# A change to a kernel

A Trainium2 kernel in raw Bass. Each change is traced through the code before it is run; then its result is given, and at the end why.

## The inputs

From the reference program:

~~~python
D_MODEL = 1024
BATCH = 1
SEQ = 128
DEPTH = 2
DEC_BATCH = 1
DEC_SEQ = 256
PAST_LEN = 128
GRID_W = 64
N_MOD = 9
FFN_HIDDEN = 2816
NORM_EPS = 1e-6
GLA_HEADS = 6
GLA_DK = 32
GLA_DV = 64
GLA_QK = GLA_HEADS * GLA_DK
GLA_WIDTH = GLA_HEADS * GLA_DV
GLA_RANK = 16
GLA_TAU = 16.0
GLA_CHUNK = 64
GLA_COLS = 2 * GLA_QK + 2 * GLA_WIDTH + 2 * GLA_RANK
HY_WIDTH = 256
HY_BANDS = 16
HY_EMB = 1 + 2 * HY_BANDS
HY_HIDDEN = 64
HY_CONV_W = 3
HY_TARGET = 1e-2
HY_FAST = 0.3
HY_SLOW = 1.5
HY_COLS = 3 * HY_WIDTH
RW_HEADS = 6
RW_N = 64
RW_WIDTH = RW_HEADS * RW_N
RW_DECAY_RANK = 32
RW_AAA_RANK = 32
RW_GATE_RANK = 64
RW_LN_EPS = 64e-5
RW_COLS = 3 * RW_WIDTH + 2 * RW_DECAY_RANK + RW_AAA_RANK + RW_GATE_RANK
MIX_WIDTH = GLA_WIDTH + HY_WIDTH + RW_WIDTH
IN_COLS = GLA_COLS + HY_COLS + RW_COLS
kernel_name = 'hymba_gla_hyena_rwkv7_flow_backbone_step'
~~~

The reference program's inputs, by name, type and shape:

~~~text
x_prompt: float32 [1, 128, 1024]
x_sample: float32 [1, 256, 1024]
state_gla: float32 [1, 2, 2, 6, 32, 64]
state_rwkv: float32 [1, 2, 2, 6, 64, 64]
c: float32 [1, 1024]
c_ctx: float32 [1024]
ada_w: float32 [2, 1024, 9216]
ada_b: float32 [2, 9216]
ffn1_norm: float32 [2, 1024]
ffn1_w_in: float32 [2, 1024, 5632]
ffn1_w_out: float32 [2, 2816, 1024]
mix_norm: float32 [2, 1024]
mix_w_in: float32 [2, 1024, 3264]
mix_w_out: float32 [2, 1024, 1024]
gla_alpha_w2: float32 [2, 2, 16, 192]
gla_alpha_b: float32 [2, 2, 192]
gla_norm: float32 [2, 64]
hy_conv_w: float32 [2, 3, 768]
hy_conv_b: float32 [2, 768]
hy_w1: float32 [2, 33, 64]
hy_b1: float32 [2, 64]
hy_w2: float32 [2, 64, 64]
hy_b2: float32 [2, 64]
hy_freq: float32 [2, 2, 64]
hy_w3: float32 [2, 64, 512]
hy_bias: float32 [2, 256]
rw_mu: float32 [2, 1312]
rw_w0: float32 [2, 2, 384]
rw_w2: float32 [2, 2, 32, 384]
rw_a0: float32 [2, 384]
rw_a2: float32 [2, 32, 384]
rw_g2: float32 [2, 64, 384]
rw_k_k: float32 [2, 384]
rw_k_a: float32 [2, 384]
rw_r_k: float32 [2, 6, 64]
rw_ln_w: float32 [2, 384]
rw_ln_b: float32 [2, 384]
ffn2_norm: float32 [2, 1024]
ffn2_w_in: float32 [2, 1024, 5632]
ffn2_w_out: float32 [2, 2816, 1024]
final_norm: float32 [1024]
~~~

## The kernel

This version passes the check below. Parts that the changes do not touch are left out, as marked.

~~~python
import math
from contextlib import ExitStack
import numpy as np
import concourse.bass as bass
from concourse import mybir
D_MODEL, DEPTH, N_MOD, FFN = 1024, 2, 9, 2816
CTX, LAT, GRID_W = 128, 256, 64
TOK = CTX + LAT
KT = D_MODEL // 128
C = 64
NCH = TOK // C
PADT = TOK + 4
GLA_H, GLA_DK, GLA_DV, GLA_RANK, GLA_TAU = 6, 32, 64, 16, 16.0
# ... lines 14 to 16 left out
RW_H, RW_N = 6, 64
RW_W = RW_H * RW_N
NP = RW_H // 2
GLA_COLS = 2 * GLA_QK + 2 * GLA_W + 2 * GLA_RANK
HY_COLS = 3 * HY_W
# ... lines 22 to 26 left out
ADA_T = ADA_W // 128
# ... lines 28 to 32 left out
PAD_AT = (1, CTX + 3)
def chan_columns():
    at, cols = 0, {}
# ... lines 36 to 55 left out
class Steps:
    def __init__(self, names):
        self.names = names.split()
        self.at = 0
        assert len(set(self.names)) == len(self.names)
    def __getitem__(self, name):
        return self.names.index(name) + 1
    def step(self, name):
        assert self.names[self.at] == name, (self.names[self.at], name)
        self.at += 1
        return 1
def build(nc, x_in, cond, ada_w, ada_b, w1_in, w1_out, mix_in, mix_out, w2_in, w2_out, gains, final_gain, chan, lowrank_a,
# ... lines 68 to 73 left out
    def sb(scope, name, shape, dt=F32):
        names[0] += 1
        return scope.enter_context(nc.sbuf_tensor(f"{name}_{names[0]}", shape, dt))
    with stack:
# ... lines 78 to 92 left out
        PS = stack.enter_context(nc.psum_tensor("ps", [128, 8 * 512], F32))
# ... lines 94 to 96 left out
        def cst(name, lo=0, hi=None, p0=0, p1=128):
            a, b = CONST[name]
            return CST[p0:p1, a + lo:(b if hi is None else a + hi)]
        def bank(b, n=512, p0=0, p1=128):
            return PS[p0:p1, b * 512:b * 512 + n]
        def chn(name, k=0, p0=0, p1=128):
            return CHN[p0:p1, CH[name] + k:CH[name] + k + 1]
        def mm(out, lhsT, rhs, start=True, stop=True):
            return nc.tensor.matmul(out, lhsT, rhs, start=start, stop=stop)
# ... lines 106 to 115 left out
        class Ada:
# ... lines 117 to 126 left out
            def products(self, pe, n):
                for i in range(self.at, min(self.at + n, self.groups * KT)):
                    g, kt, u = i // KT, i % KT, i // (KT // 2)
# ... lines 130 to 137 left out
            def row(self, act, g):
                act.wait_ge(self.used, 2 * g + 2)
                nc.scalar.activation(self.ROW[:, g, :], bank(self.banks[g], ADA_W, 0, 2), ACT.Copy).then_inc(self.row_done, 1)
            def turn(self, pe, b):
                for g in range(self.groups):
                    pe.wait_ge(self.row_done, g + 1)
                    for t in range(ADA_T):
                        at = b * 512 + 2 * (g * ADA_T + t)
# ... lines 146 to 153 left out
        def first_stage(groups):
            load_done, cond_done, x_done, sq_done, acc_done, silu_done = SEMS[0:6]
            with ExitStack() as scope, nc.Block() as block:
# ... lines 157 to 191 left out
                def _(dve):
# ... lines 193 to 196 left out
                    for dt in range(1, KT):
                        dve.wait_ge(sq_done, dt + 1)
                        dve.wait_ge(acc_done, dt)
                        nc.vector.tensor_tensor(ACC[:, :], ACC[:, :], SQ[:, dt, :], ALU.add).then_inc(acc_done, 1)
# ... lines 201 to 212 left out
        def derived_parameters(dve, done):
# ... lines 214 to 216 left out
            nc.vector.tensor_scalar(DRV[:, 22:25], CHN[:, CH["k_a"]:CH["k_a"] + 3], -1.0, 1.0, ALU.mult, ALU.add).then_inc(done, 1)
        class Stream:
# ... lines 219 to 224 left out
            def load(self, sp, j, s, k, src, cols):
                if type(k) is not int or j + s * k >= 2:
                    sp.wait_ge(self.rest_ready, k * s + (j - 1))
                sp.dma_start(self.RAW[:, j % 2, 0:cols], src).then_inc(self.raw_full[j % 2], 16)
# ... lines 229 to 253 left out
        class Norm:
# ... lines 255 to 272 left out
            def sum(self, pe):
                pe.wait_ge(self.acc_done, KT - 1)
                mm(bank(7, TOK), cst("ones"), self.RSTD[:, :]).then_inc(self.sum_done, 1)
# ... lines 276 to 278 left out
            def heads(self, act, first_split=None):
# ... lines 280 to 289 left out
                for dt in range(KT):
# ... lines 291 to 293 left out
                    nc.scalar.activation(HHI[:, dt, :], self.SQ[:, dt, :], ACT.Copy).then_inc(self.head_done, 1)
            def normalise(self, dve, first_split=None):
# ... lines 296 to 300 left out
                def rest(dt):
# ... lines 302 to 318 left out
        def ffn_stage(lay, which, w_in, w_out, w_mixo):
# ... lines 320 to 325 left out
            with ExitStack() as scope, nc.Block() as block:
# ... lines 327 to 388 left out
                def _(dve):
# ... lines 390 to 434 left out
                    def add_next(k, slot):
# ... lines 436 to 438 left out
                        else:
                            dve.wait_ge(nsum_done, k)
                            nc.vector.tensor_tensor(NACC[:, :], NACC[:, :], NSQ[:, slot, :], ALU.add).then_inc(nsum_done, 1)
# ... lines 442 to 445 left out
                def _(pe):
# ... lines 447 to 457 left out
                    def in_pair(k, last):
                        for j in range(2):
# ... lines 460 to 462 left out
                            for t in range(2):
                                for kt in range(KT):
                                    if type(k) is int and k == 0 and j == 0 and t == 0:
                                        pe.wait_ge(N.rest_done, kt + 1)
# ... lines 467 to 487 left out
        def mix_in_stage(lay, P, PR):
            pb_done, pad_done = SEMS[11:13]
            with ExitStack() as scope, nc.Block() as block:
# ... lines 491 to 511 left out
                def _(act):
                    N.root(act)
                    N.heads(act, lambda: W.split_head(act, 0, 2, 0, 2048))
                    def body(j, k, permuted):
# ... lines 516 to 518 left out
                        for t in range(2):
# ... lines 520 to 523 left out
                            dst, src = row[:, PAD_AT[1]:PAD_AT[1] + LAT], ps[:, CTX:TOK]
                            if permuted:
                                dst = dst.rearrange("p (c r) -> p c r", r=LAT // GRID_W)
                                src = src.rearrange("p (r c) -> p c r", c=GRID_W)
# ... lines 528 to 542 left out
                def _(pe):
                    def body(j, k, permuted):
# ... lines 545 to 547 left out
                        for t in range(2):
                            for kt in range(KT):
                                if type(k) is int and k == 0 and j == 0 and t == 0:
                                    pe.wait_ge(N.rest_done, kt + 1)
# ... lines 552 to 556 left out
        CHUNKS = [(PAD_AT[0] - 1 if c < 2 else PAD_AT[1] - 1 - CTX) + C * c for c in range(NCH)]
# ... lines 558 to 561 left out
        def hyena_stage(lay, P):
# ... lines 563 to 568 left out
            with ExitStack() as scope, nc.Block() as block:
# ... lines 570 to 592 left out
                def _(pe):
# ... lines 594 to 628 left out
                    for ct in range(2):
                        for s, (a, b) in ((1, SEGS[0]), (0, SEGS[1])):
                            for i in range(4):
                                kt, q = i // 2, i % 2
# ... lines 633 to 636 left out
                def _(act):
# ... lines 638 to 649 left out
                    nc.scalar.activation(HHI[:, 3:5, :], OT[:, :, :], ACT.Copy).then_inc(act_done, AC.step("head"))
                @block.vector
                def _(dve):
# ... lines 653 to 670 left out
                    for i in (1, 2):
                        u = H[:, i - 1, :]
                        dve.wait_ge(pe_done, PE[f"h{i}"])
                        nc.vector.tensor_scalar(u, bank(i - 1, TOK, 0, HY_HID), chn("hy_b", i - 1, 0, HY_HID),
                                                chn("hy_f", i - 1, 0, HY_HID), ALU.add, ALU.mult).then_inc(dve_done, DV.step(f"a{i}"))
# ... lines 676 to 717 left out
                    nc.vector.tensor_tensor(HLO[:, 3:5, :], OT[:, :, :], HHI[:, 3:5, :].bitcast(F32), ALU.subtract)\
                        .then_inc(dve_done, DV.step("rest"))
# ... lines 720 to 727 left out
        def gla_stage(lay, P, PR, TG, AL):
# ... lines 729 to 736 left out
            with ExitStack() as scope, nc.Block() as block:
                K1 = sb(scope, "k_tile1", [64, W386])
                XB = sb(scope, "decay_in", [128, 4, W386])
                EX = sb(scope, "exp", [128, 4, W386])
                CU = sb(scope, "cum", [128, 4, W386])
# ... lines 742 to 748 left out
                TMP = sb(scope, "state_sum", [128, 2, 2, 2, GLA_DV])
                FIN = sb(scope, "final_state", [128, 2, 2, GLA_DV])
# ... lines 751 to 758 left out
                def _(sp):
# ... lines 760 to 763 left out
                    sp.dma_start(gla_out0[ds(lay, 1), :, :, :].rearrange("o p z v -> (o p) z v"), FIN[:, 0, :, :]).then_inc(load_done, 16)
                    sp.dma_start(gla_out1[ds(lay, 1), :, :, :].rearrange("o p z v -> (o p) z v"), FIN[0:64, 1, :, :]).then_inc(load_done, 16)
                    sp.wait_ge(load_done, 64)
                @block.tensor
                def _(pe):
# ... lines 769 to 773 left out
                    last.then_inc(pe_done, PE.step("decay"))
# ... lines 775 to 777 left out
                    last.then_inc(pe_done, PE.step("vt"))
# ... lines 779 to 784 left out
                    last.then_inc(pe_done, PE.step("kt"))
                    pe.wait_ge(act_done, AC["kt"])
                    for z in range(2):
                        for c in range(NCH):
                            e, tt = c % 2, c // 2
# ... lines 790 to 826 left out
                def _(act):
# ... lines 828 to 840 left out
                    act.wait_ge(pe_done, PE["vt"])
                    nc.scalar.activation(VT[:, :, :], PS[:, 4 * 512:7 * 512].rearrange("p (t c) -> p t c", t=3)[:, :, 0:GLA_W], ACT.Copy)\
                        .then_inc(act_done, AC.step("vt"))
                    act.wait_ge(pe_done, PE["kt"])
                    nc.scalar.activation(KTK[:, :, :, :].rearrange("p z t c -> p (z t) c"),
                                         PS[:, 0:6 * 256].rearrange("p (n c) -> p n c", c=256)[:, :, 0:GLA_QK], ACT.Copy)\
                        .then_inc(act_done, AC.step("kt"))
# ... lines 848 to 858 left out
                    for i in range(3):
                        act.wait_ge(dve_done, DV[f"out{i}"])
                        nc.scalar.activation(HHI[:, i, :], OT[:, i, :], ACT.Copy).then_inc(act_done, AC.step(f"head{i}"))
                @block.vector
                def _(dve):
                    nc.vector.tensor_copy(K1[:, :], P[64:128, T_QK1, 1:1 + W386]).then_inc(dve_done, DV.step("k1"))
                    dve.wait_ge(pe_done, PE["decay"])
# ... lines 866 to 896 left out
                    last.then_inc(dve_done, DV.step("zero"))
                    dve.wait_ge(dve_done, DV["zero"])
                    dve.wait_ge(pe_done, PE["upd"])
                    dve.wait_ge(load_done, 32)
                    for i in range(3):
# ... lines 902 to 909 left out
                        for t, n, _, _ in HALF:
                            for z, s, c in moves:
                                out = FIN[0:n, t, z, :] if s == 0 and i == 1 else SS[0:n, t, z, c + (1, -1)[z], :]
                                end = CHUNKS[c] + (C - 1, 0)[z]
# ... lines 914 to 945 left out
                    last.then_inc(dve_done, DV.step("og"))
                    def inverse(i):
                        nc.vector.reciprocal(SN[:, i, :], SN[:, i, :]).then_inc(dve_done, DV.step(f"rn{i}"))
                    def out(i):
                        dve.wait_ge(dve_done, DV[f"rn{i}"])
                        for a, b, at in sides:
                            last = nc.vector.tensor_tensor(OT[:, i, a:b], SN[:, i, a:b], SG[:, i, at:at + b - a], ALU.mult)
                        last.then_inc(dve_done, DV.step(f"out{i}"))
                    def rest(i):
                        dve.wait_ge(act_done, AC[f"head{i}"])
                        nc.vector.tensor_tensor(HLO[:, i, :], OT[:, i, :], HHI[:, i, :].bitcast(F32), ALU.subtract)\
                            .then_inc(dve_done, DV.step(f"rest{i}"))
# ... lines 958 to 963 left out
                    rest(0)
                    out(2)
                    rest(1)
                    rest(2)
            zero_semaphores()
        def rwkv_stage(lay, pr, PR, TG, AL, groups):
# ... lines 970 to 984 stand in the diff
                KX = sb(scope, "k_scaled", [128, TOK])
                KX2 = sb(scope, "square", [128, TOK])
                RS = sb(scope, "std", [128, TOK])
                AA = sb(scope, "a", [128, TOK])
                KM = sb(scope, "k_mod", [128, TOK])
                RK = sb(scope, "rk", [128, TOK])
# ... lines 991 to 993 left out
                CUM = sb(scope, "cum", [128, 2, TOK])
                E1 = sb(scope, "decay_incl", [128, 2, TOK])
                E2 = sb(scope, "decay_inv", [128, 2, TOK])
                E3 = sb(scope, "decay_excl", [128, 2, TOK])
                AR = sb(scope, "ar_identity", [128, 2, NCH, 3, C])
                BK = sb(scope, "bk", [128, 2, NCH, 2, C])
# ... lines 1000 to 1019 stand in the diff
                ada_first = lay * N_ADA + (ADA_FIRST + pr * groups)
                def half(e):
                    return slice(64 * e, 64 * e + 64)
                def chunks(t):
                    return [(z, s, ((t, 1 - t), (2 + t, 5 - t))[s][z]) for z in Z2 for s in Z2 if t < 2 or s == 1]
                def pchn(name, k=0):
                    return CHN[:, ds(pr + (CH[name] + k), 1)]
                def gram(e):
                    return PS[:, e * 1536:e * 1536 + 1536].rearrange("p (b x) -> p b x", x=512)[:, :, 0:384].rearrange("p b (k y) -> p b k y", y=192)
                def by_block(ap):
                    return ap.rearrange("p (b k) t -> p b k t", k=2)
                def put_u(copy, t, e):
                    for z in Z2:
                        cs = [c for zz, s, c in chunks(t) if zz == z]
                        n = len(cs)
                        src = PS[half(e), 512 + (2 * z + 2 - n) * 64:512 + (2 * z + 2) * 64].rearrange("p (n v) -> p n v", v=RW_N)
                        last = copy(UV[half(e), z, cs[0]:cs[-1] + 1:max(cs[-1] - cs[0], 1), e, :], src)
                    return last
                PROBS = [(c, e) for c in range(NCH) for e in Z2]
                @block.sync
                def _(sp):
                    sp.dma_start(ST[:, 0, 1:4:2, :], rw_s0[ds(lay * NP + pr, 1), :, :, :].rearrange("o p z v -> (o p) z v"))\
# ... lines 1042 to 1048 left out
                def _(pe):
                    pe.wait_ge(act_done, AC["w2"])
                    mm(bank(0, TOK), W2[0:32, :], TG[0:32, :])
                    mm(bank(1, TOK), W2[32:64, :], TG[32:64, :]).then_inc(pe_done, PE.step("loww"))
                    pe.wait_ge(dve_done, DV["a2"])
                    mm(bank(2, TOK), A2, AL[:, :])
                    mm(bank(3, TOK), W2[64:128, :], TG[64:128, :]).then_inc(pe_done, PE.step("low"))
                    pe.wait_ge(dve_done, DV["kx2"])
                    mm(bank(4, TOK), cst("heads"), KX2[:, :]).then_inc(pe_done, PE.step("kk"))
                    ADA.products(pe, 2)
                    pe.wait_ge(dve_done, DV["v"])
                    for c, e in PROBS:
                        last = mm(PS[half(1 - e), 3072 + c * C:3072 + c * C + C], RKV[:, 2, c * C:c * C + C],
                                  cst("ident", 64 * e, 64 * e + 64))
                    last.then_inc(pe_done, PE.step("vt"))
                    ADA.products(pe, 6)
                    if beside_gram == 2:
                        pe.wait_ge(act_done, AC["siga"])
                        ADA.products(pe, 8)
                    for z in Z2:
                        pe.wait_ge(dve_done, DV[f"ab{z}"])
                        if z == 0:
                            pe.wait_ge(act_done, AC["vt"])
                            pe.wait_ge(ADA.row_done, beside_gram)
                            pe.wait_ge(pool_done, PL["identity"])
                        else:
                            pe.wait_ge(dve_done, DV["mr0"])
# ... lines 1076 to 1135 stand in the diff
                    for t in range(4):
                        pe.wait_ge(dve_done, DV[f"st{t - 1}" if t else "s9_1"])
                        if t == 0:
                            pe.wait_ge(load_done, 16)
                        now = chunks(t)
# ... lines 1141 to 1149 stand in the diff
                        ADA.products(pe, 1)
                        pe.wait_ge(dve_done, DV[f"x{t}"])
                        for z, s, c in now:
                            m = 2 * z + s
                            for e in Z2:
                                last = mm(PS[half(e), 512 + m * 64:512 + m * 64 + 64], Y[half(e), z, c, :], XS[half(e), m, :])
                        last.then_inc(pe_done, PE.step(f"u{t}"))
                        ADA.products(pe, 1)
                        pe.wait_ge(dve_done, DV[f"u{t}"])
                        pe.wait_ge(act_done, AC[f"u{t}"])
                        if t < 3:
                            for z, s, c in now:
                                m = 2 * z + s
                                for e in Z2:
# ... lines 1164 to 1175 stand in the diff
                    pe.wait_ge(dve_done, DV["o"])
                    mm(bank(0, TOK), cst("heads"), O[:, :]).then_inc(pe_done, PE.step("mu"))
                    pe.wait_ge(act_done, AC["sq"])
                    mm(bank(1, TOK), cst("heads"), RK[:, :]).then_inc(pe_done, PE.step("var"))
                    ADA.turn(pe, 2)
                @block.gpsimd
                def _(pool):
# ... lines 1183 to 1197 stand in the diff
                    act.wait_ge(pe_done, PE["loww"])
                    for z in Z2:
                        last = nc.scalar.activation(SIG[:, z, :], bank(z, TOK), ACT.Sigmoid, bias=pchn("w0", 3 * z))
                    last.then_inc(act_done, AC.step("sigw"))
                    act.wait_ge(pe_done, PE["low"])
                    nc.scalar.activation(AA[:, :], bank(2, TOK), ACT.Sigmoid, bias=pchn("a0")).then_inc(act_done, AC.step("siga"))
                    act.wait_ge(dve_done, DV["kfloor"])
                    nc.scalar.activation(RS[:, :], RS[:, :], ACT.Sqrt).then_inc(act_done, AC.step("kstd"))
                    nc.scalar.activation(G2[:, :], bank(3, TOK), ACT.Copy).then_inc(act_done, AC.step("g"))
                    act.wait_ge(pe_done, PE["vt"])
                    act.wait_ge(pool_done, PL["identity"])
                    for z in Z2:
                        for e in Z2:
                            last = nc.scalar.activation(UV[half(1 - e), z, :, e, :],
                                                        bank(6, TOK)[half(1 - e)].rearrange("p (c v) -> p c v", v=RW_N), ACT.Copy)
                    last.then_inc(act_done, AC.step("vt"))
                    act.wait_ge(dve_done, DV["cum"])
                    nc.scalar.activation(E1[:, :, :], CUM[:, :, :], ACT.Exp, scale=-DECAY).then_inc(act_done, AC.step("e1"))
                    nc.scalar.activation(E2[:, :, :], CUM[:, :, :], ACT.Exp, scale=DECAY).then_inc(act_done, AC.step("e2"))
                    act.wait_ge(dve_done, DV["cx"])
                    nc.scalar.activation(E3[:, :, :], CX[:, :, :], ACT.Exp, scale=-DECAY).then_inc(act_done, AC.step("e3"))
# ... lines 1219 to 1245 stand in the diff
                        act.wait_ge(pe_done, PE[f"u{t}"])
                        put_u(nc.scalar.copy, t, 1).then_inc(act_done, AC.step(f"u{t}"))
                        if groups > 2 and t == 2:
                            ADA.row(act, 4)
                    act.wait_ge(pe_done, PE["o3"])
                    nc.scalar.activation(RS[:, :], bank(4, TOK), ACT.Copy).then_inc(act_done, AC.step("ob"))
                    if groups > 2:
                        ADA.row(act, groups - 1)
                    act.wait_ge(dve_done, DV["oc"])
                    nc.scalar.activation(RK[:, :], OC[:, :], ACT.Square).then_inc(act_done, AC.step("sq"))
                    act.wait_ge(pe_done, PE["var"])
                    nc.scalar.activation(RS[:, :], bank(1, TOK), ACT.Sqrt, scale=1.0 / RW_N, bias=cst_lneps).then_inc(act_done, AC.step("std"))
                    act.wait_ge(dve_done, DV["out"])
                    nc.scalar.activation(HHI[:, ds(pr + 5, 1), :].rearrange("p o t -> p (o t)"), OTU[:, :], ACT.Copy)\
                        .then_inc(act_done, AC.step("head"))
                @block.vector
                def _(dve):
                    def wait_own(name):
                        dve.wait_ge(dve_done, DV[name])
                    def tt(out, a, b, op, name):
                        return nc.vector.tensor_tensor(out, a, b, op).then_inc(dve_done, DV.step(name))
                    nc.vector.tensor_copy(A2, LRA[0:32, ds(pr * 128 + GLA_QK, 128)]).then_inc(dve_done, DV.step("a2"))
# ... lines 1268 to 1273 left out
                    nc.vector.tensor_scalar(KX[:, :], k, pchn("k_k"), None, ALU.mult).then_inc(dve_done, DV.step("kx"))
                    wait_own("kx")
                    tt(KX2[:, :], KX[:, :], KX[:, :], ALU.mult, "kx2")
                    mixed(0, "r")
                    dve.wait_ge(pe_done, PE["kk"])
                    nc.vector.tensor_scalar(RS[:, :], bank(4, TOK), 1e-24, None, ALU.max).then_inc(dve_done, DV.step("kfloor"))
                    wait_own("r")
                    mixed(2, "v")
                    dve.wait_ge(act_done, AC["sigw"])
                    nc.vector.tensor_tensor_scan(CUM[:, 0, :], cst("scan", 0, TOK), SIG[:, 0, :], 0.0, ALU.mult, ALU.add)
                    nc.vector.tensor_tensor_scan(CUM[:, 1, ::-1], cst("scan", TOK, 2 * TOK)[:, ::-1], SIG[:, 1, ::-1], 0.0, ALU.mult, ALU.add)\
                        .then_inc(dve_done, DV.step("cum"))
                    wait_own("cum")
                    tt(CX[:, :, :], CUM[:, :, :], SIG[:, :, :], ALU.subtract, "cx")
                    dve.wait_ge(act_done, AC["kstd"])
                    nc.vector.reciprocal(RS[:, :], RS[:, :]).then_inc(dve_done, DV.step("kinv"))
                    wait_own("kinv")
                    tt(KK[:, :], KX[:, :], RS[:, :], ALU.mult, "kk")
                    nc.vector.tensor_scalar(KM[:, :], AA[:, :], pchn("k_a"), DRV[:, ds(pr + 22, 1)], ALU.mult, ALU.add)\
                        .then_inc(dve_done, DV.step("kt"))
                    wait_own("kt")
                    nc.vector.scalar_tensor_tensor(BN[:, :], KK[:, :], -1.0, AA[:, :], ALU.mult, ALU.mult).then_inc(dve_done, DV.step("bn"))
                    wait_own("kt")
                    tt(KM[:, :], k, KM[:, :], ALU.mult, "km")
                    wait_own("km")
                    nc.vector.scalar_tensor_tensor(RK[:, :], r, pchn("r_k"), KM[:, :], ALU.mult, ALU.mult).then_inc(dve_done, DV.step("rk"))
                    dve.wait_ge(act_done, AC["e3"])
                    def ch(ap):
                        return ap.rearrange("p (c t) -> p c t", t=C)
                    for z in Z2:
                        nc.vector.tensor_tensor(AR[:, z, :, 0, :], ch(KK[:, :]), ch(E3[:, z, :]), ALU.mult)
                        nc.vector.tensor_tensor(AR[:, z, :, 1, :], ch(r), ch(E1[:, z, :]), ALU.mult)
                        for e in Z2:
                            h = half(e)
                            nc.vector.tensor_tensor(BK[h, z, :, e, :], ch(BN[h, :]), ch(E2[h, z, :]), ALU.mult)
                            last = nc.vector.tensor_tensor(BK[h, z, :, 1 - e, :], ch(KM[h, :]), ch(E2[h, z, :]), ALU.mult)
                        last.then_inc(dve_done, DV.step(f"ab{z}"))
                    nc.vector.memset(ST[:, 0, 0:4:2, :], 0.0).then_inc(dve_done, DV.step("st_init"))
                    def mask(name, w):
                        return cst(name, w * C, w * C + C).unsqueeze(1).to_broadcast([128, NCH, C])
# ... lines 1314 to 1361 stand in the diff
                            tt(Y[:, z, :, :], XQ[:, z, :, 1, :], ch(bank(4 * z + 2, TOK)), ALU.add, f"s{i}_{z}")
                    for t in range(4):
                        now = chunks(t)
                        ms = slice(0, 4) if t < 2 else slice(1, 4, 2)
                        dve.wait_ge(pe_done, PE[f"x{t}"])
                        nc.vector.tensor_copy(XS[:, ms, :], bank(0, 256).rearrange("p (m v) -> p m v", v=64)[:, ms, :])\
                            .then_inc(dve_done, DV.step(f"x{t}"))
                        if t == 0:
                            dve.wait_ge(pe_done, PE["bonus"])
                            tt(BON[:, :], bank(2, TOK), v, ALU.mult, "bon")
                            wait_own("bon")
                            nc.vector.scalar_tensor_tensor(BON[:, :], BON[:, :], pchn("ln_b"), G2[:, :], ALU.add, ALU.mult)\
                                .then_inc(dve_done, DV.step("bl"))
                            wait_own("bl")
                            nc.vector.tensor_scalar(G2[:, :], G2[:, :], pchn("ln_w"), None, ALU.mult).then_inc(dve_done, DV.step("gw"))
                        dve.wait_ge(pe_done, PE[f"u{t}"])
                        put_u(nc.vector.tensor_copy, t, 0).then_inc(dve_done, DV.step(f"u{t}"))
                        if t == 3:
                            break
# ... lines 1381 to 1396 stand in the diff
                    nc.vector.scalar_tensor_tensor(OC[:, :], bank(0, TOK), -1.0 / RW_N, O[:, :], ALU.mult, ALU.add).then_inc(dve_done, DV.step("oc"))
                    wait_own("oc")
                    tt(O[:, :], OC[:, :], G2[:, :], ALU.mult, "og")
                    dve.wait_ge(act_done, AC["std"])
                    nc.vector.reciprocal(RS[:, :], RS[:, :]).then_inc(dve_done, DV.step("rinv"))
                    wait_own("rinv")
                    tt(OC[:, :], O[:, :], RS[:, :], ALU.mult, "on")
                    wait_own("on")
                    nc.vector.tensor_tensor(OTU[:, 0:CTX], OC[:, 0:CTX], BON[:, 0:CTX], ALU.add)
                    grid = "p (c r) -> p c r"
                    nc.vector.tensor_tensor(OTU[:, CTX:TOK].rearrange("p (r c) -> p c r", c=GRID_W),
                                            OC[:, CTX:TOK].rearrange(grid, c=GRID_W), BON[:, CTX:TOK].rearrange(grid, c=GRID_W), ALU.add)\
# ... lines 1409 to 1412 left out
                    tt(HLO[h].rearrange("p o t -> p (o t)"), OTU[:, :], HHI[h].rearrange("p o t -> p (o t)").bitcast(F32), ALU.subtract, "rest")
# ... lines 1414 to 1468 left out
    before = (t[:, None] < t[None, :], t[:, None] > t[None, :])
# ... lines 1470 to 1513 left out
def kernel(x_prompt, x_sample, state_gla, state_rwkv, c, c_ctx, ada_w, ada_b, ffn1_norm, ffn1_w_in, ffn1_w_out, mix_norm, mix_w_in,
# ... lines 1515 to 1529 left out
        both = np.stack([g.reshape(L, D_MODEL, FT, 128), u.reshape(L, D_MODEL, FT, 128)], 3)
# ... lines 1531 to 1542 left out
    rk, wl, al, gl = np.split(w[:, :, GLA_COLS + HY_COLS:], np.cumsum([3 * RW_W, 64, 32]), axis=2)
# ... lines 1544 to 1611 left out
~~~

## The check

Each version is built for the chip and then run in the instruction-level simulator with its race detector on. The run must end, and the outputs must be finite and agree with the reference within bounds. A version can fail by a data race, a semaphore race, a deadlock, NaN or inf, wrong values, a read of memory that it has not written, or a refusal by the build. The simulator fills memory that was never written with NaN and refuses most reads of bytes that still belong to an earlier tile.

## Change 1, to the kernel above

~~~diff
--- before.py
+++ after.py
@@ -970,15 +970,14 @@
             load_done, pe_done, act_done, dve_done, pool_done = SEMS[0:5]
             Z2 = range(2)
             inv = [f"s{i}_{z}" for i in range(1, 10) for z in Z2]
-            PE = Steps("loww low kk vt gram0 gram1 " + " ".join(inv) + " " +
+            PE = Steps("loww low kk vt gram0 nat0 gram1 nat1 " + " ".join(inv) + " " +
                        "x0 bonus u0 s0 o0 " + " ".join(f"x{t} u{t} s{t} o{t}" for t in (1, 2)) + " x3 u3 o3 mu var")
-            AC = Steps("w2 sigw siga kstd g vt e1 e2 e3 bd0 bt0 bd1 bt1 " + " ".join(f"s{i}_{z}" for i in (1, 2, 3, 5, 6) for z in Z2) +
+            AC = Steps("w2 sigw siga kstd g vt e1 e2 e3 bt0 bt1 " + " ".join(f"s{i}_{z}" for i in (1, 2, 3, 5, 6) for z in Z2) +
                        " u0 u1 u2 u3 ob sq std head")
-            DV = Steps("a2 k_s k kx kx2 r_s r kfloor v_s v cum cx kinv kk kt bn km rk ab0 ab1 st_init d0 mr0 q0 d1 mr1 q1 " +
-                       " ".join(f"s{i}_{z}" for i in ("1", "2t", "2", "3") for z in Z2) +
-                       " s4b_0 s4b_1 s4_0 s4_1 " + " ".join(f"s{i}_{z}" for i in (6, 7, 8, 9) for z in Z2) +
-                       " x0 bon bl gw u0 t0 st0 " + " ".join(f"x{t} u{t} t{t} st{t}" for t in (1, 2)) + " x3 u3 o oc og rinv on out rest")
-            PL = Steps("identity zero et0 et1")
+            DV = Steps("a2 k_s k kx kx2 r_s r kfloor v_s v cum cx kinv kk kt bn km rk ab0 ab1 st_init t0 mr0 d0 q0 t1 mr1 d1 q1 " +
+                       " ".join(f"s{i}_{z}" for i in (1, 2, 3, 4, 7, 8, 9) for z in Z2) +
+                       " x0 bon bl gw u0 sum0 st0 " + " ".join(f"x{t} u{t} sum{t} st{t}" for t in (1, 2)) + " x3 u3 o oc og rinv on out rest")
+            PL = Steps("identity decay")
             DECAY = math.exp(-0.5)
             with ExitStack() as scope, nc.Block() as block:
                 RKV = sb(scope, "rkv", [128, 3, TOK])
@@ -1000,20 +999,19 @@
                 MR = sb(scope, "gram", [128, 2, NCH, 2, 2 * C])
                 BT = sb(scope, "bk_tok", [128, 2, NCH, 2, RW_N])
                 XQ = sb(scope, "power_and_q", [128, 2, NCH, 2, C])
-                BD = [sb(scope, f"diag_{i}", [128, 2, NCH, 128]) for i in range(5)]
                 UV = sb(scope, "uv", [128, 2, NCH, 2, RW_N])
                 ST = sb(scope, "state_t", [128, 2, 4, RW_N])
+                DEC = sb(scope, "chunk_decay", [128, 4, 4])
                 CX, O, OC, OTU = SIG, KX, KX2, RK
                 W2, A2 = MR[:, 0, 0, 0, :], MR[0:32, 0, 0, 1, :]
                 XS, TMP = (BK[:, z, 0:2, :, :].rearrange("p c x t -> p (c x) t") for z in Z2)
-                FIN = BK[:, 0, 2, :, :]
+                FIN = ST[:, 0, 0:4:2, :]
                 KK, BN = KX, AA
                 def by_chunk(buf):
                     return buf[:, :, :].rearrange("p z (c t) -> p z c t", t=C)
                 D, D2, D4, Y = by_chunk(CX), by_chunk(E2), by_chunk(E3), by_chunk(CUM)
                 ET, GS = by_chunk(RKV), D4
-                BT1, BD1, BD2, BT2, BET = BD
-                BD4, BT4, BD8, BQ, BEX = BT1, BD1, BD2, BT1, BD1
+                D8, EX = D2, D
                 SH, SHT = (E[:, :, :].rearrange("p z t -> p (z t)")[:, 0:W386] for E in (E3, E2))
                 ADA = Ada(scope, SEMS[5:10], 2, [7, 2, 7, 0, 6, 7] if groups > 2 else [7, 7])
                 beside_gram = 2 if groups > 2 else 1
@@ -1076,60 +1074,65 @@
                             pe.wait_ge(act_done, AC["bt0"])
                         for c, e in PROBS:
                             at = (3 * e + c // 2) * 512 + (c % 2) * 192
-                            mm(PS[:, at:at + 192], BK[half(e), z, c, :, :].rearrange("p x t -> p (x t)"),
-                               AR[half(e), z, c, :, :].rearrange("p x t -> p (x t)"))
+                            last = mm(PS[:, at:at + 192], BK[half(e), z, c, :, :].rearrange("p x t -> p (x t)"),
+                                      AR[half(e), z, c, :, :].rearrange("p x t -> p (x t)"))
+                        last.then_inc(pe_done, PE.step(f"gram{z}"))
+                        if z:
+                            pe.wait_ge(dve_done, DV["d0"])
+                        for c, e in PROBS:
                             last = mm(bank(6, TOK, 64 * e, 64 * e + 64)[:, c * C:c * C + C], AR[half(e), z, c, 0, :], BK[half(e), z, c, e, :])
-                        last.then_inc(pe_done, PE.step(f"gram{z}"))
+                        last.then_inc(pe_done, PE.step(f"nat{z}"))
                         ADA.products(pe, 6 if z else 2)
                     pe.wait_ge(ADA.row_done, beside_gram + 1)
                     def each(z, b, lhsT, rhs):
-                        for c in range(NCH):
-                            last = mm(PS[:, b * 512 + c * C:b * 512 + c * C + C], lhsT[:, z, c, :], rhs(c))
+                        for c, e in PROBS:
+                            last = mm(PS[half(e), b * 512 + c * C:b * 512 + c * C + C], lhsT(c, e), rhs(c, e))
                         return last
                     def q_of(z):
-                        return lambda c: XQ[:, z, c, 1, :]
+                        return lambda c, e: XQ[half(e), z, c, 1, :]
                     def t_of(z):
-                        return lambda c: XQ[:, z, c, 0, :]
+                        return lambda c, e: XQ[half(e), z, c, 0, :]
                     def of(buf, z):
-                        return lambda c: buf[:, z, c, :]
+                        return lambda c, e: buf[half(e), z, c, :]
+                    def eye(c, e):
+                        return cst("istack", 0, None, 64 * e, 64 * e + 64)
                     for z in Z2:
-                        pe.wait_ge(act_done, AC[f"bd{z}"])
-                        pe.wait_ge(dve_done, DV["mr1"])
+                        pe.wait_ge(dve_done, DV["q1"] if z else DV["mr1"])
                         pe.wait_ge(act_done, AC["bt1"])
-                        each(z, 4 * z + 2, BT1, of(D, z))
-                        each(z, 4 * z + 3, BD1, t_of(z)).then_inc(pe_done, PE.step(f"s1_{z}"))
+                        each(z, 4 * z + 2, t_of(z), of(D, z))
+                        each(z, 4 * z + 3, of(D, z), t_of(z)).then_inc(pe_done, PE.step(f"s1_{z}"))
                     for z in Z2:
                         pe.wait_ge(dve_done, DV[f"s1_{z}"])
                         pe.wait_ge(act_done, AC[f"s1_{z}"])
-                        for c in range(NCH):
-                            mm(PS[:, 2048 * z + c * 128:2048 * z + c * 128 + 128], BD2[:, z, c, :], XQ[:, z, c, :, :].rearrange("p x t -> p (x t)"))
-                        each(z, 4 * z + 2, BT2, of(D2, z)).then_inc(pe_done, PE.step(f"s2_{z}"))
+                        for c, e in PROBS:
+                            mm(PS[half(e), 2048 * z + c * 128:2048 * z + c * 128 + 128], D2[half(e), z, c, :],
+                               XQ[half(e), z, c, :, :].rearrange("p x t -> p (x t)"))
+                        each(z, 4 * z + 2, t_of(z), of(D2, z)).then_inc(pe_done, PE.step(f"s2_{z}"))
                     for z in Z2:
                         pe.wait_ge(dve_done, DV[f"s2_{z}"])
                         pe.wait_ge(act_done, AC[f"s2_{z}"])
-                        each(z, 4 * z + 3, BD4, q_of(z))
-                        each(z, 4 * z + 2, BT4, of(D4, z)).then_inc(pe_done, PE.step(f"s3_{z}"))
+                        each(z, 4 * z + 3, of(D4, z), q_of(z))
+                        each(z, 4 * z + 2, t_of(z), of(D4, z)).then_inc(pe_done, PE.step(f"s3_{z}"))
                         ADA.products(pe, 2)
                     for z in Z2:
                         pe.wait_ge(dve_done, DV[f"s3_{z}"])
                         pe.wait_ge(act_done, AC[f"s3_{z}"])
-                        each(z, 4 * z + 3, BD8, q_of(z)).then_inc(pe_done, PE.step(f"s4_{z}"))
+                        each(z, 4 * z + 3, of(D8, z), q_of(z)).then_inc(pe_done, PE.step(f"s4_{z}"))
                         ADA.products(pe, 1)
                     for z in Z2:
-                        pe.wait_ge(dve_done, DV[f"s4b_{z}"])
-                        each(z, 4 * z + 2, BQ, lambda c: cst("istack")).then_inc(pe_done, PE.step(f"s5_{z}"))
+                        pe.wait_ge(dve_done, DV[f"s4_{z}"])
+                        each(z, 4 * z + 2, q_of(z), eye).then_inc(pe_done, PE.step(f"s5_{z}"))
                         ADA.products(pe, 1)
                     for z in Z2:
                         pe.wait_ge(act_done, AC[f"s5_{z}"])
-                        pe.wait_ge(dve_done, DV[f"s4_{z}"])
-                        pe.wait_ge(pool_done, PL[f"et{z}"])
-                        each(z, 4 * z + 3, BET, of(GS, z)).then_inc(pe_done, PE.step(f"s6_{z}"))
+                        each(z, 4 * z + 3, of(ET, z), of(GS, z)).then_inc(pe_done, PE.step(f"s6_{z}"))
                     for i in (7, 8, 9):
                         for z in Z2:
                             if i == 7:
                                 pe.wait_ge(act_done, AC[f"s6_{z}"])
-                            pe.wait_ge(dve_done, DV[f"s{i - 1}_{z}"])
-                            each(z, 4 * z + 2, BEX, q_of(z) if i == 7 else of(Y, z)).then_inc(pe_done, PE.step(f"s{i}_{z}"))
+                            else:
+                                pe.wait_ge(dve_done, DV[f"s{i - 1}_{z}"])
+                            each(z, 4 * z + 2, of(EX, z), q_of(z) if i == 7 else of(Y, z)).then_inc(pe_done, PE.step(f"s{i}_{z}"))
                     if groups > 2:
                         pe.wait_ge(ADA.row_done, 4)
                     pe.wait_ge(act_done, AC["vt"])
@@ -1141,9 +1144,11 @@
                         for z, s, c in now:
                             m = 2 * z + s
                             for e in Z2:
-                                out = PS[half(e), m * 64:m * 64 + 64]
-                                mm(out, AR[half(e), z, c, 0, :], ST[half(e), t % 2, m, :], True, False)
-                                last = mm(out, MR[:, z, c, e, 0:C], UV[:, z, c, e, :], False, True)
+                                mm(PS[half(e), m * 64:m * 64 + 64], AR[half(e), z, c, 0, :], ST[half(e), t % 2, m, :], (z, s, c) == now[0], False)
+                        for z, s, c in now:
+                            m = 2 * z + s
+                            for e in Z2:
+                                last = mm(PS[half(e), m * 64:m * 64 + 64], MR[:, z, c, e, 0:C], UV[:, z, c, e, :], False, (z, s, c) == now[-1])
                         last.then_inc(pe_done, PE.step(f"x{t}"))
                         if t == 0:
                             mm(bank(2, TOK), cst("heads"), RK[:, :]).then_inc(pe_done, PE.step("bonus"))
@@ -1164,12 +1169,16 @@
                                     last = mm(PS[half(e), 2560 + m * 64:2560 + m * 64 + 64], BT[:, z, c, e, :], UV[:, z, c, e, :])
                             last.then_inc(pe_done, PE.step(f"s{t}"))
                             ADA.products(pe, 1)
+                        ends = [[(s, c) for zz, s, c in now if zz == z] for z in Z2]
+                        for z, s, c in now:
+                            for e in Z2:
+                                mm(bank(3 + z, TOK, 64 * e, 64 * e + 64)[:, c * C:c * C + C], UV[:, z, c, e, :], MR[:, z, c, e, C:2 * C],
+                                   (s, c) == ends[z][0], False)
                         for z, s, c in now:
                             m = 2 * z + s
                             for e in Z2:
-                                out = bank(3 + z, TOK, 64 * e, 64 * e + 64)[:, c * C:c * C + C]
-                                mm(out, UV[:, z, c, e, :], MR[:, z, c, e, C:2 * C], True, False)
-                                last = mm(out, ST[half(e), t % 2, m, :], AR[half(e), z, c, 1, :], False, True)
+                                last = mm(bank(3 + z, TOK, 64 * e, 64 * e + 64)[:, c * C:c * C + C], ST[half(e), t % 2, m, :],
+                                          AR[half(e), z, c, 1, :], False, (s, c) == ends[z][-1])
                         last.then_inc(pe_done, PE.step(f"o{t}"))
                         ADA.products(pe, 1)
                     ADA.products(pe, 48)
@@ -1183,15 +1192,13 @@
                     for z in Z2:
                         nc.gpsimd.tensor_copy(AR[:, z, :, 2, :], cst("istack").unsqueeze(1).to_broadcast([128, NCH, C]))
                     nc.gpsimd.memset(UV[:, :, :, :, :].rearrange("p z c e v -> p (z c e v)"), 0.0).then_inc(pool_done, PL.step("identity"))
-                    for buf in BD:
-                        last = nc.gpsimd.memset(buf[:, :, :, :].rearrange("p z c t -> p (z c t)"), 0.0)
-                    last.then_inc(pool_done, PL.step("zero"))
-                    pool.wait_ge(pool_done, PL["zero"])
-                    for z in Z2:
-                        pool.wait_ge(dve_done, DV[f"mr{z}"])
-                        for e in Z2:
-                            last = nc.gpsimd.tensor_copy(BET[half(e), z, :, 64 * e:64 * e + 64], ET[half(e), z, :, :])
-                        last.then_inc(pool_done, PL.step(f"et{z}"))
+                    pool.wait_ge(act_done, AC["e1"])
+                    starts = E1[:, 1, 0:TOK:C]
+                    ends = E1[:, 0, C - 1:TOK:C]
+                    nc.gpsimd.tensor_copy(DEC[:, 0:2, 0], ends[:, 0:2])
+                    nc.gpsimd.tensor_copy(DEC[:, 0:4, 1], ends[:, 2:6])
+                    nc.gpsimd.tensor_copy(DEC[:, 0:2, 2], starts[:, 1::-1])
+                    nc.gpsimd.tensor_copy(DEC[:, 0:4, 3], starts[:, 5:1:-1]).then_inc(pool_done, PL.step("decay"))
                 @block.scalar
                 def _(act):
                     nc.scalar.activation(W2, LRW[:, ds(pr * 128, 128)], ACT.Copy).then_inc(act_done, AC.step("w2"))
@@ -1219,27 +1226,16 @@
                     for g in range(beside_gram):
                         ADA.row(act, g)
                     for z in Z2:
-                        act.wait_ge(pool_done, PL["zero"])
-                        act.wait_ge(dve_done, DV[f"d{z}"])
-                        for buf, src in ((BD1, D[:, z, :, :]), (BT1, XQ[:, z, :, 0, :])):
-                            for e in Z2:
-                                last = nc.scalar.activation(buf[half(e), z, :, 64 * e:64 * e + 64], src[half(e)], ACT.Copy)
-                        last.then_inc(act_done, AC.step(f"bd{z}"))
-                        act.wait_ge(dve_done, DV[f"mr{z}"])
+                        act.wait_ge(pe_done, PE[f"gram{z}"])
                         for e in Z2:
                             last = nc.scalar.activation(by_block(BT[:, z, :, e, :]), gram(e)[:, :, :, 128:192], ACT.Copy)
                         last.then_inc(act_done, AC.step(f"bt{z}"))
                     ADA.row(act, beside_gram)
-                    for i, diag, plain, b in ((1, BD2, D2, 2), (2, BD4, D4, 2), (3, BD8, None, 2), (5, None, GS, 2), (6, BEX, None, 3)):
+                    for i, dst, b in ((1, D2, 2), (2, D4, 2), (3, D8, 2), (5, GS, 2), (6, EX, 3)):
                         for z in Z2:
                             act.wait_ge(pe_done, PE[f"s{i}_{z}"])
-                            src = bank(4 * z + b, TOK).rearrange("p (c t) -> p c t", t=C)
-                            if diag is not None:
-                                for e in range(1 if i == 6 else 2):
-                                    last = nc.scalar.activation(diag[half(e), z, :, 64 * e:64 * e + 64], src[half(e)], ACT.Copy)
-                            if plain is not None:
-                                last = nc.scalar.activation(plain[:, z, :, :], src, ACT.Copy)
-                            last.then_inc(act_done, AC.step(f"s{i}_{z}"))
+                            nc.scalar.activation(dst[:, z, :, :], bank(4 * z + b, TOK).rearrange("p (c t) -> p c t", t=C), ACT.Copy)\
+                                .then_inc(act_done, AC.step(f"s{i}_{z}"))
                     if groups > 2:
                         ADA.row(act, 3)
                     for t in range(4):
@@ -1314,48 +1310,33 @@
                     wait_own("st_init")
                     for z in Z2:
                         dve.wait_ge(pe_done, PE[f"gram{z}"])
-                        nc.vector.tensor_tensor(D[:, z, :, :], ch(bank(6, TOK)), mask("diag", z), ALU.mult)
                         for e in Z2:
                             last = nc.vector.tensor_tensor(by_block(XQ[half(e), z, :, 0, :]), gram(e)[half(e), :, :, 0:C],
                                                            by_block(mask("diag", 1 - z)[half(e)]), ALU.mult)
-                        last.then_inc(dve_done, DV.step(f"d{z}"))
+                        last.then_inc(dve_done, DV.step(f"t{z}"))
                         for e in Z2:
                             nc.vector.tensor_tensor(by_block(ET[half(e), z, :, :]), gram(e)[half(e), :, :, 0:C],
                                                     by_block(mask("off", 1 - z)[half(e)]), ALU.mult)
                             causal = cst("causal", z * 128, z * 128 + 128).unsqueeze(1).to_broadcast([128, NCH, 128])
                             last = nc.vector.tensor_tensor(by_block(MR[:, z, :, e, :]), gram(e)[:, :, :, 0:128], by_block(causal), ALU.mult)
                         last.then_inc(dve_done, DV.step(f"mr{z}"))
-                        wait_own(f"d{z}")
+                        dve.wait_ge(pe_done, PE[f"nat{z}"])
+                        tt(D[:, z, :, :], ch(bank(6, TOK)), mask("diag", z), ALU.mult, f"d{z}")
+                        wait_own(f"t{z}")
                         tt(XQ[:, z, :, 1, :], XQ[:, z, :, 0, :], cst("istack").unsqueeze(1).to_broadcast([128, NCH, C]), ALU.add, f"q{z}")
                     wait_own("q1")
                     for z in Z2:
                         dve.wait_ge(pe_done, PE[f"s1_{z}"])
-                        src = ch(bank(4 * z + 3, TOK))
-                        for e in Z2:
-                            nc.vector.tensor_copy(BT2[half(e), z, :, 64 * e:64 * e + 64], src[half(e)])
-                        nc.vector.tensor_copy(XQ[:, z, :, 0, :], src).then_inc(dve_done, DV.step(f"s1_{z}"))
+                        nc.vector.tensor_copy(XQ[:, z, :, 0, :], ch(bank(4 * z + 3, TOK))).then_inc(dve_done, DV.step(f"s1_{z}"))
                     t4 = [PS[:, 2048 * z:2048 * z + 768].rearrange("p (c x t) -> p c x t", x=2, t=C) for z in Z2]
-                    for z in Z2:
-                        dve.wait_ge(pe_done, PE[f"s2_{z}"])
-                        for e in Z2:
-                            last = nc.vector.tensor_copy(BT4[half(e), z, :, 64 * e:64 * e + 64], t4[z][half(e), :, 0, :])
-                        last.then_inc(dve_done, DV.step(f"s2t_{z}"))
                     for i in (2, 3, 4):
                         for z in Z2:
                             dve.wait_ge(pe_done, PE[f"s{i}_{z}"])
-                            new = t4[z][:, :, 1, :] if i == 2 else ch(bank(4 * z + 3, TOK))
-                            if i == 4:
-                                for e in Z2:
-                                    last = nc.vector.tensor_tensor(BQ[half(e), z, :, 64 * e:64 * e + 64], XQ[half(e), z, :, 1, :], new[half(e)], ALU.add)
-                                last.then_inc(dve_done, DV.step(f"s4b_{z}"))
-                                continue
-                            tt(XQ[:, z, :, 1, :], XQ[:, z, :, 1, :], new, ALU.add, f"s{i}_{z}")
-                    for z in Z2:
-                        wait_own(f"s4b_{z}")
-                        tt(XQ[:, z, :, 1, :], XQ[:, z, :, 1, :], ch(bank(4 * z + 3, TOK)), ALU.add, f"s4_{z}")
-                    for z in Z2:
-                        dve.wait_ge(pe_done, PE[f"s6_{z}"])
-                        nc.vector.tensor_copy(BEX[64:128, z, :, 64:128], ch(bank(4 * z + 3, TOK))[64:128]).then_inc(dve_done, DV.step(f"s6_{z}"))
+                            if i == 2:
+                                nc.vector.tensor_copy(XQ[:, z, :, 0, :], t4[z][:, :, 0, :])
+                            else:
+                                wait_own(f"s{i - 1}_{z}")
+                            tt(XQ[:, z, :, 1, :], XQ[:, z, :, 1, :], t4[z][:, :, 1, :] if i == 2 else ch(bank(4 * z + 3, TOK)), ALU.add, f"s{i}_{z}")
                     for i in (7, 8, 9):
                         for z in Z2:
                             dve.wait_ge(pe_done, PE[f"s{i}_{z}"])
@@ -1381,16 +1362,13 @@
                         dve.wait_ge(pe_done, PE[f"s{t}"])
                         if t == 0:
                             dve.wait_ge(load_done, 16)
-                        tt(TMP[:, ms, :], bank(5, 256).rearrange("p (m v) -> p m v", v=64)[:, ms, :], ST[:, t % 2, ms, :], ALU.add, f"t{t}")
-                        wait_own(f"t{t}")
+                        tt(TMP[:, ms, :], bank(5, 256).rearrange("p (m v) -> p m v", v=64)[:, ms, :], ST[:, t % 2, ms, :], ALU.add, f"sum{t}")
+                        wait_own(f"sum{t}")
                         if t:
                             dve.wait_ge(pe_done, PE[f"o{t - 1}"])
-                        for z, s, c in now:
-                            m = 2 * z + s
-                            out = FIN[:, z, :] if s == 0 and t == 1 else ST[:, (t + 1) % 2, m, :]
-                            end = c * C + (C - 1, 0)[z]
-                            last = nc.vector.tensor_scalar(out, TMP[:, m, :], E1[:, z, end:end + 1], None, ALU.mult)
-                        last.then_inc(dve_done, DV.step(f"st{t}"))
+                        else:
+                            dve.wait_ge(pool_done, PL["decay"])
+                        tt(ST[:, (t + 1) % 2, ms, :], TMP[:, ms, :], DEC[:, t, ms].unsqueeze(2).to_broadcast([128, len(now), RW_N]), ALU.mult, f"st{t}")
                     dve.wait_ge(act_done, AC["ob"])
                     tt(O[:, :], bank(3, TOK), RS[:, :], ALU.add, "o")
                     dve.wait_ge(pe_done, PE["mu"])
~~~

### Trace

1. Hunks in order.
- Step lists: PE gains `nat0 nat1`. AC loses `bd0 bd1`. DV becomes `t0 mr0 d0 q0 t1 mr1 d1 q1`, plain `s1..s4 s7..s9`, and `sum{t}`. PL becomes `identity decay`.
- Buffers: the five `BD` tiles go. `DEC` [128,4,4] is added. `FIN` moves to `ST[:, 0, 0:4:2, :]`. `D8` is D2 and `EX` is D.
- PE: the gram (banks 0-5) signals before the bank 6 products. `each` uses 64-row halves. x{t} and o{t} open one group per bank and half.
- Pool: diagonal work goes; four decay copies from E1 arrive.
- ACT: `bt{z}` waits on `PE[f"gram{z}"]`; the inversion copies are plain.
- DVE: `t{z}` is signalled first and bank 6 is read after `nat{z}`. The inversion is shorter. The state update is one broadcast multiply.

2. Do the step names match issue order? DVE issues t0, mr0, d0, q0, t1, mr1, d1, q1, then s1_0, s1_1, s2_0 and so on, then s7 to s9: the DV list. PE issues gram0, nat0, gram1, nat1, s1_0: the PE list. ACT issues bt0, bt1, then stages 1, 2, 3, 5, 6. The asserts in `step` hold, and `sum0` no longer clashes with `t0`.

3. Is DEC right? It is read as `DEC[:, t, ms]`, so its axes are t and m. For m=0, c=t: `ends[:, 0:2]`. For m=1, c=2+t: `ends[:, 2:6]`. For m=2, c=1-t: `starts[:, 1::-1]` gives 1, 0. For m=3, c=5-t: `starts[:, 5:1:-1]` gives 5, 4, 3, 2. `ends` takes columns 63, 127, ..., 383 and `starts` 0, 64, ..., 320. At t=2, `ms` is slice(1,4,2): two entries, as `len(now)`. Rows 2 and 3 of m=0 and m=2 are unwritten, and no read touches them. Pool waits for `AC["e1"]`; DVE waits for `PL["decay"]` at t=0. Pool touches SBUF only, so the operands are legal.

4. State slots. t=0 writes ST slot 1; t=1 writes slot 0, all four m, after `PE["o0"]`; t=2 writes slot 1, m=1 and 3, after `o1`. Thus slot 0, m=0 and 2, holds the s=0 result from t=1 on, where `FIN` points. The waits before the FIN store are left out.

5. Accumulation in x{t}. Bank 0, t=0: `now[0]` is (0,0,0); each e starts once on its own two quadrants. Other first products meet clear bits and overwrite; the MR products then add. At t=2, `now` is (0,1,4), (1,1,3), and the first again starts. The Trainium skill's PSUM page states that `first_mm` clears bits, not data, over the bank and the quadrants written. In o{t}, banks 3 and 4 therefore keep earlier chunks when a new t starts, and every new chunk gets its UV product before its ST product. The values hold.

6. The inversion. s1: lhsT T gives T.T·D = D² in bank 4z+2, and lhsT D gives T² in 4z+3. s2: D2 against `[T2, Q]` writes columns c*128 in banks 4z and 4z+1, and no chunk crosses column 512. s3 gives T⁴Q and D⁸; s4 uses D8; s5 transposes Q through `eye`, 64 rows of `istack`; s6 uses ET and GS; s7 to s9 use EX. The algebra matches the block-diagonal form, restricted to halves.

7. Are the reused buffers free? D8 overwrites D2 after `PE["s3_z"]`, later than s2's reads. GS overwrites D4 after s5, later than s3. EX overwrites D after s6, later than s1. XQ slot 0 is rewritten after s1 and again after s2, both waited on. For s7 the removed `s6` DVE wait matters only to BEX; Q was finished at s4, which s5 awaited.

8. Banks on PE. gram1 waits for `mr0` and `bt0`, and nat1 for `d0`, which empties bank 6. s1_0 writes banks 2 and 3 after `mr1` and `bt1`; s1_1 writes 6 and 7 after `q1` (so d1) and after the ADA row wait. The four group-3 ADA products beside s3 go to bank 0 after `DV["s2_0"]`, which now covers both reads of `t4[0]`. These are ordered.

9. Removed waits on ACT. Before: `act.wait_ge(dve_done, DV[f"mr{z}"])` stood in front of the BT copy. Now it is `act.wait_ge(pe_done, PE[f"gram{z}"])`. DVE waits for that same event: `dve.wait_ge(pe_done, PE[f"gram{z}"])`. ACT then reads `gram(e)[:, :, :, 128:192]`: banks 0-2 for e=0 and 3-5 for e=1, all 128 partitions. DVE reads `gram(e)[half(e), :, :, 0:C]` for t{z} and ET, and `gram(e)[:, :, :, 0:128]` over all partitions for MR. The columns are disjoint, but the banks and quadrants are the same.

10. Does another line order them? For z=0, ACT's preceding ADA rows wait only on `self.used`, raised by PE. DVE waits on nothing from ACT between `e3` and these reads. Nothing makes `bt0` follow `mr0` or precede `t0`. For z=1, gram1 waits for both `mr0` and `bt0`, and then releases both engines at once. DVE has d0 and q0 ahead of t1, but they need nat0, which PE issues before gram1, so they can be done by then. ACT goes straight to bt1. The pair stays unordered in both trips.

11. Is a read beside a read a fault? The Trainium skill's PSUM page says that two engines on one bank and quadrant at once raise `PSUM_COLLISION`, ScalarE read with VectorE read included, even at disjoint columns. It asks for guards by bank and quadrant. The old `mr{z}` wait had no data purpose for BT, which needs only PE's result; it kept these reads apart. Other pairs keep apart: stage 1 puts ACT on 4z+2 and DVE on 4z+3, and `put_u` splits by half.

12. Weighing. The values, step counts, buffer reuse and decay table hold, and no wait cycle appears. The fault is the unordered ACT and DVE access to banks 0-5 after gram0, met in the first RWKV pass. The remaining doubt is whether the detector counts two reads as a bank conflict. The forecast is a PSUM bank conflict between the BT copies and the DVE mask products.

Verdict before the run: it fails with a data race (chance of passing: 33 in 100).

### Result

The version failed with a data race.

~~~text
PsumBankConflict: PSUM bank conflict (core 0): Activation READ(ps) and the earlier DVE READ(ps) both use PSUM bank 0, partitions 0-31, and nothing orders them: the earlier instruction is DVE instruction #381 and engine Activation is only synchronized with DVE instructions through #370.
Prior Instruction I-4305 : DVE TensorTensor out=[dt.float32@gram_90_set:[[3072, 128], [256, 6], [1, 128]]] in=[dt.float32@ps_set:[[4096, 128], [512, 3], [192, 2], [1, 128]], dt.float32@const_4_set+384:[[2756, 128], [0, 3], [0, 2], [1, 128]]] op=AluOpType.mult 
Current Instruction I-4064 : ACT Activation wait:S[s1]>=5 out=[dt.float32@bk_tok_91_set:[[1536, 128], [128, 6], [1, 64]]] in=[dt.float32@ps_set+128:[[4096, 128], [512, 3], [192, 2], [1, 64]], 0, 1, 0] func=ActivationFunctionType.Copy 
~~~

## Trying a fix

Step 9 found this. Instruction #381 is DVE's all-partition mask product into `MR` (gram_90), colliding with ACT's `BT` copy (bk_tok_91) on bank 0; ACT is synchronized only through DVE #370. The repair supplies `mr{z}` before the copy, ordering it behind DVE's reads of the shared banks.

~~~diff
--- before.py
+++ after.py
@@ -1227,5 +1227,5 @@
                         ADA.row(act, g)
                     for z in Z2:
-                        act.wait_ge(pe_done, PE[f"gram{z}"])
+                        act.wait_ge(dve_done, DV[f"mr{z}"])
                         for e in Z2:
                             last = nc.scalar.activation(by_block(BT[:, z, :, e, :]), gram(e)[:, :, :, 128:192], ACT.Copy)
~~~

`mr{z}` follows every DVE read of banks 0-5 in that trip, and DVE itself waited for the gram, so the copy stays behind PE too. No cycle arises: `mr0` needs only gram0, and gram1 follows nat0, `mr0` and `bt0`. Later DVE reads use bank 6 until stage 1, which waits for `bt1`. Step counts are unchanged. The remaining risk is a hidden second fault in the shorter inversion, the open accumulation groups or the left-out lines around FIN. Chance of passing: 85 in 100.

The patched version passed the check.

The run confirms that DVE's mask products before ACT's copies satisfy the check, here only (not run on a chip). This cures the fault by restoring the old wait, and gives up overlap between copy and products. By the printed code, DVE waiting for `bt{z}` before `t{z}` would also serve (not run). Two claims need correcting. "Later DVE reads use bank 6 until stage 1": `t1` reads banks 0-5, after gram1, which itself waits for `bt0` and so keeps those reads behind the first copy. "`mr0` needs only gram0": DVE first does `wait_own("st_init")`, which waits for its own earlier memset and adds no cycle.

## Why change 1 failed

The rule that decides the case is in the Trainium skill's PSUM page: two engines that access one bank and quadrant at once collide, reads with reads included. By that page a chip would raise `PSUM_COLLISION` and mostly return wrong data whenever the reads overlap (not run). Before the change, `act.wait_ge(dve_done, DV[f"mr{z}"])` protected the copy, and gram1's wait for `bt0` kept the next trip apart.

The trace in hindsight. The decision came in step 9, where both engines were seen to wait for one PE event and share banks 0-5, and in step 10, where no other line orders them; step 11 brought the read-with-read rule. Recounted and holding: the DEC chunk order and four ADA products beside s3. Step 10's claim that `self.used` is raised by PE rests on left-out lines. Step 12's doubt, whether two reads count, is settled: the detector reports READ against READ. The patched version keeps the plain inversion copies, the decay table and the longer accumulation groups, and passes with them.

To carry over. When a change replaces a consumer's wait on another engine by a wait on the producer of a PSUM bank, check whether the old wait also kept two engines' accesses to that bank and quadrant apart, reads included. Disjoint columns or read-only access do not make an overlap safe; any other ordering between the two engines does, if it has the earlier access complete before the later one starts.
